# A change to a kernel

A Trainium2 kernel in raw Bass. Each change is traced through the code before it is run; then its result is given, and at the end why.

## The inputs

From the reference program:

~~~python
D_MODEL = 2048
BATCH = 1
SEQ = 256
DEPTH = 1
PLE_DIM = 256
GDN_HEADS = 8
GDN_DK = 128
GDN_DV = 128
GDN_CONV = 4
GDN_CHUNK = 64
MOBA_HEADS = 8
MOBA_DH = 128
MOBA_BLOCK = 256
MOBA_TOPK = 3
MOBA_Q_BLOCK = 64
D_FF = -(-8 * D_MODEL // (3 * 256)) * 256
RMS_EPS = 1e-6
GDN_QK_W = GDN_HEADS * GDN_DK
GDN_V_W = GDN_HEADS * GDN_DV
MOBA_W = MOBA_HEADS * MOBA_DH
MIX_W = GDN_V_W + MOBA_W
IN_SPLITS = (GDN_QK_W, GDN_QK_W, GDN_V_W, GDN_V_W, GDN_HEADS, GDN_HEADS, MOBA_W, MOBA_W, MOBA_W)
IN_W = sum(IN_SPLITS)
CONV_W = 2 * GDN_QK_W + GDN_V_W
kernel_name = "hybrid_gdn_moba_parallel_heads"
_drawn_inputs = setup_inputs
def setup_inputs(seed: int = 0) -> dict:
    key = jax.random.key(seed)
    ks = jax.random.split(key, 20)
    f32 = jnp.float32
    nrm = lambda k, shape, s: jax.random.normal(k, shape, f32) * s
    gain = lambda k, shape: 1.0 + 0.02 * jax.random.normal(k, shape, f32)
    dt = jnp.exp(jax.random.uniform(ks[6], (DEPTH, GDN_HEADS), f32, np.log(1e-3), np.log(1e-1)))
    return {
        "x": jax.random.normal(ks[0], (BATCH, SEQ, D_MODEL), f32),
        "p": jax.random.normal(ks[1], (DEPTH, BATCH, SEQ, PLE_DIM), f32),
        "attn_norm": gain(ks[2], (DEPTH, D_MODEL)),
        "w_in": nrm(ks[3], (DEPTH, D_MODEL, IN_W), D_MODEL ** -0.5),
        "conv_w": nrm(ks[4], (DEPTH, CONV_W, GDN_CONV), GDN_CONV ** -0.5),
        "A_log": jnp.log(jax.random.uniform(ks[5], (DEPTH, GDN_HEADS), f32, 1.0, 16.0)),
        "dt_bias": dt + jnp.log(-jnp.expm1(-dt)),
        "gdn_norm": gain(ks[7], (DEPTH, GDN_DV)),
        "q_norm": gain(ks[8], (DEPTH, MOBA_DH)),
        "k_norm": gain(ks[9], (DEPTH, MOBA_DH)),
        "w_o": nrm(ks[10], (DEPTH, MIX_W, D_MODEL), MIX_W ** -0.5),
        "ffn_norm": gain(ks[11], (DEPTH, D_MODEL)),
        "w_gate": nrm(ks[12], (DEPTH, D_MODEL, D_FF), D_MODEL ** -0.5),
        "w_up": nrm(ks[13], (DEPTH, D_MODEL, D_FF), D_MODEL ** -0.5),
        "w_down": nrm(ks[14], (DEPTH, D_FF, D_MODEL), D_FF ** -0.5),
        "ple_norm": gain(ks[15], (DEPTH, D_MODEL)),
        "w_ple_gate": nrm(ks[16], (DEPTH, D_MODEL, D_MODEL), D_MODEL ** -0.5),
        "w_ple_proj": nrm(ks[17], (DEPTH, PLE_DIM, D_MODEL), PLE_DIM ** -0.5),
    }
def setup_inputs(seed=0):
    import zlib
    import numpy as np
    out = dict(_drawn_inputs(seed))
    spreads = {}
    factors = {'attn_norm': 4.014,
     'gdn_norm': 7.059,
     'q_norm': 8.0,
     'k_norm': 8.0,
     'ffn_norm': 12.793,
     'ple_norm': 200.0,
     'p': 8.0,
     'w_ple_gate': 8.0,
     'w_ple_proj': 8.0}
    for name, (base, spread) in spreads.items():
        noise = np.random.default_rng([zlib.crc32(name.encode()), seed]).standard_normal(out[name].shape)
        drawn = base * np.exp(spread * noise) if base else spread * noise
        out[name] = __import__('jax').numpy.asarray(drawn.astype(out[name].dtype))
    for name, factor in factors.items():
        out[name] = (out[name] * factor).astype(out[name].dtype)
    return out
~~~

## The kernel

This version passes the check below. Parts that the changes do not touch are left out, as marked.

~~~python
from contextlib import ExitStack
import concourse.bass as bass
from concourse import mybir
ALU = mybir.AluOpType
ACT = mybir.ActivationFunctionType
AX_X = mybir.AxisListType.X
F32 = mybir.dt.float32
F32R = mybir.dt.float32r
P = 128
TOK = 256
NT = TOK // P
D = 2048
KT = D // P
CB = 512
FF = 5632
HEADS = 8
HG = 4
PLE = 256
CONV = 4
EPS = 1e-6
BANKS = 4
RING = 4
KU = 2
LEAD = 3
CHAN = 3 * HEADS
C_Z, C_BA, C_MOBA = 3 * HEADS * P, 4 * HEADS * P, 4 * HEADS * P + 2 * HEADS
LEVELS = 7
NEG = -1e30
UPB = KT // KU
U_PP, B_PP = 0, 0
U_QKV, B_QKV = U_PP + 4, 4
U_Z, B_Z = U_QKV + 6 * UPB, 10
U_MIX, B_MIX = U_Z + 2 * UPB, 12
U_WO, B_WO = U_MIX + 6 * UPB, 18
FF_A, FF_B = 6, 5
U_GUA, B_GUA = U_WO + 4 * UPB, 22
U_DA, B_DA = U_GUA + FF_A * 2 * UPB, 22 + 2 * FF_A
U_GUB, B_GUB = U_DA + 4 * (FF_A * 4 // KU), B_DA + 4
U_DB, B_DB = U_GUB + FF_B * 2 * UPB, B_GUB + 2 * FF_B
U_PG, B_PG = U_DB + 4 * (FF_B * 4 // KU), B_DB + 4
UNITS = U_PG + 4 * UPB
assert not any(u % RING for u in (U_QKV, U_Z, U_MIX, U_WO, U_GUA, U_DA, U_GUB, U_DB, U_PG))
QKV_BLOCKS = [(kind, half) for half in range(2) for kind in range(3)]
H2 = P // 2
SPLIT_STEPS = {f"{n}{l}" for n in "YZ" for l in range(1, LEVELS - 1)} | {f"TT{LEVELS - 2}"}
LATER = {"o_s": "o", "o_n": "o", "rest": "gcrow", "m_sq": "mT", "m_n": "mT"}
def chunk_steps(b):
    steps = ["q_tok", "k_tok", "gcrow", "v_tok", "rest", "gramQ", "gramA"]
    for l in range(1, LEVELS - 1):
        steps += [f"Y{l}", f"Z{l}"]
    steps += [f"TT{LEVELS - 2}", f"Y{LEVELS - 1}", "ZT"]
    if b % 2:
        steps += ["ks", "u", "qs", "o", "rest", "o_s", "rest", "o_n", "rest", "ogT"]
    else:
        steps += ["u", "S", "o", "rest", "o_s", "rest", "rest", "o_n", "rest", "ogT"]
    return [(s, b) for s in steps]
def plan():
    first = [("p", 0)]
    gates = [("baT", 0), ("ba", 0), ("gc", 0)]
    even, odd = chunk_steps(0) + chunk_steps(2), chunk_steps(1) + chunk_steps(3)
    lag = 2
    pairs = [(odd[i - lag:i - lag + 1] if i >= lag else []) + even[i:i + 1] for i in range(len(odd) + lag)]
    at = {u: [[], []] for u in range(UNITS)}
    at[U_PP][1].append(("gains", 0))
    for g in range(KT // 2):
        at[U_QKV - 1 + g // 4][g // 2 % 2].append(("x", g))
    at[U_QKV + 3][1].append(("taps", 0))
    slots = [U_QKV + n * UPB + j for n in range(3, 6) for j in range(4, UPB)] + list(range(U_Z + 4, U_WO - 4))
    for n, steps in enumerate(pairs):
        at[slots[n * len(slots) // len(pairs)]][1] += steps
    for j in range(4):
        for t in range(NT):
            u = U_MIX + (1 + j) * UPB + 2 + t
            at[u][1].append(("m_sq", 2 * j + t))
            at[u + 2][1].append(("m_n", 2 * j + t))
            at[u + 3 + t][0].append(("mT", 2 * j + t))
    for i, u in enumerate((U_WO - 9, U_WO - 6, U_WO - 3, U_WO)):
        for k in range(2):
            at[u][k].append(("sc", 2 * i + k))
            at[u + 2][k].append(("pT", 2 * i + k))
            at[u + 4][k].append(("pv", 2 * i + k))
    for n in range(4):
        for g in range(2):
            at[U_WO + (n + 1) * UPB + 2][g].append(("hA", 2 * n + g))
            at[(U_DB + (n + 1) * (FF_B * 4 // KU) if n < 3 else U_PG) + 3][g].append(("hB", 2 * n + g))
    order = first + [s for u in range(U_QKV + UPB) for k in at[u] for s in k] + gates
    order += [s for u in range(U_QKV + UPB, UNITS) for k in at[u] for s in k]
    position = {s: n for n, s in enumerate(order)}
    last_read, uses, banks = [-1] * BANKS, [0] * BANKS, {}
    for n, (s, b) in enumerate(order):
        if s not in LATER:
            for key in [(s, b)] + ([(s + "+", b)] if s in SPLIT_STEPS else []):
                i = last_read.index(min(last_read))
                banks[key] = i, uses[i]
                uses[i] += 1
                last_read[i] = position[s, b]
    banks.update({(s, b): banks[LATER[s], b] for s, b in order if s in LATER})
    return first, at, banks
def build(nc, A):
    FIRST, AT, BANK_OF = plan()
    with ExitStack() as ctx:
        place = [16512]
        def sb(name, shape, dtype=F32, at=None):
            size = 4
            for n in shape[1:]:
                size *= n
            where = place[0] if at is None else at
            if at is None:
                place[0] += (size + 31) // 32 * 32
            return nc.alloc_sbuf_tensor_at(name, shape, dtype, offset=where)
        def sem(name):
            return ctx.enter_context(nc.semaphore(name))
        def bank(name):
            return ctx.enter_context(nc.psum_tensor(name, [P, CB], F32))
        xT_hi = sb("xT_hi", [P, KT, TOK], F32R)
        xT_lo = sb("xT_lo", [P, KT, TOK], F32R)
        raw = [sb(f"raw{i}", [P, KU, CB]) for i in range(RING)]
        w_hi = [sb(f"w_hi{i}", [P, KU, CB], F32R) for i in range(RING)]
        w_lo = [sb(f"w_lo{i}", [P, KU, CB], F32R) for i in range(RING)]
        mix = place[0]
        KIB = 1024
        place[0] += 64 * KIB
        ch = sb("ch", [P, CHAN, TOK], at=mix)
# ... lines 124 to 128 left out
        G = [{n: sb(f"{n}{c}", [P, HG, P], at=mix + (40 + 12 * c + 2 * i) * KIB) for i, n in enumerate(names)}
# ... lines 130 to 136 left out
        gate_s = [sb(f"gate_s{t}", [P, CB], at=mix + (48 + 2 * t) * KIB) for t in range(NT)]
# ... lines 138 to 152 left out
        pp = sb("pp", [P, NT, D], at=res + 16 * KIB)
# ... lines 154 to 169 left out
        NROW = 3 * KT + 3
        rows = sb("rows", [NROW, P])
        gains = sb("gains", [P, NROW + 2])
        G_ATTN, G_FFN, G_PLE, G_GDN, G_Q, G_K = 0, KT, 2 * KT, 3 * KT, 3 * KT + 1, 3 * KT + 2
        G_QS, G_OG = NROW, NROW + 1
# ... lines 175 to 190 left out
        h_s, h_ms, h_rs = ([sb(f"{n}{i}", [P, NT]) for i in range(2)] for n in ("h_s", "h_ms", "h_rs"))
        pair = [[bank(f"pair{i}{t}") for t in range(2)] for i in range(2)]
        bg = [bank(f"bg{i}") for i in range(BANKS)]
        raw_landed = [sem(f"raw_landed{i}") for i in range(RING)]
        hi_ready, lo_ready, unit_used = sem("hi_ready"), sem("lo_ready"), sem("unit_used")
        pair_free = [sem("pair_free0"), sem("pair_free1")]
        bank_full = [sem(f"bank_full{i}") for i in range(BANKS)]
        bank_free = [sem(f"bank_free{i}") for i in range(BANKS)]
        x_landed, p_landed = [[sem(f"x_landed{t}{q}") for q in range(2)] for t in range(NT)], sem("p_landed")
        x_again = [sem(f"x_again{n}") for n in range(4)]
        small_landed, rows_landed, ba_landed = sem("small_landed"), sem("rows_landed"), sem("ba_landed")
        masks_ready, consts_ready, out_landed = sem("masks_ready"), sem("consts_ready"), sem("out_landed")
        x_sq, x_rstd, x_scaled = [sem("x_sq0"), sem("x_sq1")], sem("x_rstd"), sem("x_scaled")
        x_part, taps_landed = sem("x_part"), sem("taps_landed")
        gain_s, x_hi, p_hi, ba_hi, ba_lo = sem("gain_s"), sem("x_hi"), sem("p_hi"), sem("ba_hi"), sem("ba_lo")
        tap3, taps, conv_sig = sem("tap3"), sem("taps"), sem("conv_sig")
        beta_ready, dt_dve, dt_act, g_ready, egc_ready = (
            sem(n) for n in ("beta_ready", "dt_dve", "dt_act", "g_ready", "egc_ready"))
        q_sum, q_mean, k_sq, k_sum, k_mean, len_ready, fac_ready, ftri_ready = (
            sem(n) for n in ("q_sum", "q_mean", "k_sq", "k_sum", "k_mean", "len_ready", "fac_ready", "ftri_ready"))
        gtri_ready, gap_ready, exp_ready, decay_ready, kd_ready, join_mid, tt0 = (
            sem(n) for n in ("gtri_ready", "gap_ready", "exp_ready", "decay_ready", "kd_ready", "join_mid", "tt0"))
        t_ready = [sem("t_ready0"), sem("t_ready1")]
        r_ready, o_sq, o_sum, o_rstd, o_scaled, og_ready, og_hi_ready = (
            sem(n) for n in ("r_ready", "o_sq", "o_sum", "o_rstd", "o_scaled", "og_ready", "og_hi_ready"))
        z_sig, m_sq, m_sum, m_rstd, mn_ready = (sem(n) for n in ("z_sig", "m_sq", "m_sum", "m_rstd", "mn_ready"))
        max_ready, exp_done, rsum_ready, p_ready, om_hi_ready = (
            sem(n) for n in ("max_ready", "exp_done", "rsum_ready", "p_ready", "om_hi_ready"))
        h_sq, h_sum, h_rstd, h_hi = sem("h_sq"), sem("h_sum"), sem("h_rstd"), sem("h_hi")
        gate_sig, act_hi_ready = sem("gate_sig"), sem("act_hi_ready")
        ff_full, ff_free = [sem("ff_full0"), sem("ff_full1")], [sem("ff_free0"), sem("ff_free1")]
        pg_mul, out_ready = sem("pg_mul"), sem("out_ready")
        def where(step):
            i, use = BANK_OF[step]
            return bg[i], i, use
        def wait_full(eng, step):
            _, i, use = where(step)
            eng.wait_ge(bank_full[i], use + 1)
        def wait_read(eng, step):
            _, i, use = where(step)
            eng.wait_ge(bank_free[i], use + 1)
        def read_out(step, instruction):
            instruction.then_inc(bank_free[where(step)[1]], 1)
        def halves(ap):
            return ap[:, 0:HG * H2].rearrange("p (h n) -> p h n", h=HG)
        def over_heads_half(ap):
            return ap.unsqueeze(1).to_broadcast([P, HG, H2])
        def wait_full_both(eng, step, b):
            wait_full(eng, (step, b))
            wait_full(eng, (step + "+", b))
        def heads(ap):
            return ap.rearrange("p (h n) -> p h n", h=HG)
        def over_cols(ap):
            return ap.unsqueeze(2).to_broadcast([P, HG, P])
        def over_heads(ap):
            return ap.unsqueeze(1).to_broadcast([P, HG, P])
        def wait_block(eng, last_unit):
            eng.wait_ge(unit_used, last_unit + 1)
        def wait_pair_read(eng, block):
            eng.wait_ge(pair_free[block % 2], 2 * (block // 2 + 1))
        w_in = A["w_in"][0].rearrange("(k p) n -> p k n", p=P)
        w_o = A["w_o"][0].rearrange("(k p) n -> p k n", p=P)
# ... lines 253 to 258 left out
        out_d = A["out"][0].rearrange("(t p) n -> p t n", p=P)
        block = ctx.enter_context(nc.Block())
        @block.sync
        def _(sp):
            def load(u, j, w, k, col):
                if not isinstance(u, int) or u >= RING:
                    sp.wait_ge(lo_ready, u - (RING - 1))
                sp.dma_start(raw[j % RING][:], w[:, k:k + KU, bass.ds(col, CB)]).then_inc(raw_landed[j % RING], 16)
            def load_x(t):
                for q in range(2):
                    cs = slice(q * (D // 2), (q + 1) * (D // 2))
                    sp.dma_start(h[:, t, cs], x_d[:, t, cs]).then_inc(x_landed[t][q], 16)
            sp.dma_start(p_in[:], A["p"][0, 0].rearrange("(t p) n -> p t n", p=P)).then_inc(p_landed, 16)
            for b in range(4):
                load(U_PP + b, b, w_pp, 0, b * CB)
                if b in (1, 2):
                    load_x(b - 1)
            for j in range(6 * UPB):
                kind, half = QKV_BLOCKS[j // UPB]
                load(U_QKV + j, j, w_in, KU * (j % UPB), kind * HEADS * P + half * CB)
                if j == 2:
                    sp.dma_start(tap_rows[:], A["conv_w"][0].rearrange("(m p) j -> m (p j)", p=P)).then_inc(taps_landed, 16)
                    sp.dma_start(a_log[:], A["A_log"].to_broadcast([P, HEADS])).then_inc(small_landed, 16)
                    sp.dma_start(dt_b[:], A["dt_bias"].to_broadcast([P, HEADS])).then_inc(small_landed, 16)
                if j == 3:
                    sp.dma_start(wba_raw[:], w_in[:, :, C_BA:C_MOBA]).then_inc(ba_landed, 16)
            for j in range(2 * UPB):
                load(U_Z + j, j, w_in, KU * (j % UPB), C_Z + j // UPB * CB)
            with sp.Fori(0, 3) as i:
                for j in range(2 * UPB):
                    load(i * (2 * UPB) + (U_MIX + j), j, w_in, KU * (j % UPB), i * (2 * CB) + (C_MOBA + j // UPB * CB))
            for b in range(4):
                for j in range(UPB):
                    load(U_WO + b * UPB + j, j, w_o, KU * j, b * CB)
            for u0, u1, n, at in ((U_GUA, U_DA, FF_A, 0), (U_GUB, U_DB, FF_B, FF_A)):
                with sp.Fori(0, n) as i:
                    for j in range(2 * UPB):
                        w = w_gate if j < UPB else w_up
                        load(i * (2 * UPB) + (u0 + j), j, w, KU * (j % UPB), i * CB + at * CB)
                per = n * 4 // KU
                with sp.Fori(0, 2) as i:
                    for j in range(2 * per):
                        load(i * (2 * per) + (u1 + j), j, w_down, at * 4 + KU * (j % per),
                             i * (2 * CB) + j // per * CB)
            with sp.Fori(0, 2) as i:
                for j in range(2 * UPB):
                    load(i * (2 * UPB) + (U_PG + j), j, w_pg, KU * (j % UPB), i * (2 * CB) + j // UPB * CB)
            for b in range(3):
                sp.wait_ge(out_ready, NT * (b + 1))
                sp.dma_start(out_d[:, :, b * CB:(b + 1) * CB], h[:, :, b * CB:(b + 1) * CB]).then_inc(out_landed, 16)
            for t in range(NT):
                sp.wait_ge(out_ready, NT * 3 + t + 1)
                sp.dma_start(out_d[:, t, 3 * CB:], h[:, t, 3 * CB:]).then_inc(out_landed, 16)
            sp.wait_ge(out_landed, 16 * (3 + NT))
        @block.gpsimd
        def _(pool):
            g = nc.gpsimd
            n = 0
            def mask(ins):
                nonlocal n
                n += 1
                ins.then_inc(masks_ready, 1)
                pool.wait_ge(masks_ready, n)
            mask(g.memset(half[:], -0.5))
            mask(g.memset(root[:], 0.5))
            mask(g.memset(ones[:], 1.0))
            mask(g.memset(ident[:], 0.0))
            g.affine_select(out=ident[:], in_=ident[:], compare_op=ALU.not_equal, fill=1.0, base=0,
                            pattern=[[-1, P]], channel_multiplier=1).then_inc(consts_ready, 1)
            def rstd(out, mid, ss, scale, eps, done, count):
                g.tensor_scalar(mid, ss, scale, eps, ALU.mult, ALU.add).then_inc(done, 1)
                pool.wait_ge(done, 2 * count + 1)
                g.tensor_tensor(out, mid, half[:, 0:mid.shape[1]], ALU.pow).then_inc(done, 1)
            for t in range(NT):
                pool.wait_ge(x_sq[t], 1)
                rstd(x_rs[:, t:t + 1], x_ms[:, t:t + 1], x_ss[:, t:t + 1], 1.0 / D, EPS, x_rstd, t)
            mask(g.affine_select(out=triu[:], in_=ones[:], compare_op=ALU.is_ge, fill=0.0, base=0,
                                 pattern=[[1, P]], channel_multiplier=-1))
# ... lines 337 to 360 left out
            def post(step, b):
                c, hg = b % 2, b // 2
                B = G[c]
                hs = slice(HG * hg, HG * hg + HG)
                if step == "q_tok":
                    pool.wait_ge(q_sum, b + 1)
                    g.tensor_tensor(B["Y"][:], over_heads(triu[:]), over_cols(sc["g"][:, c, hs]),
                                    ALU.mult).then_inc(gtri_ready, 1)
                elif step == "k_tok":
                    pool.wait_ge(k_mean, b + 1)
                    g.tensor_tensor(k_len[c][:], k_ms[c][:], root[:, 0:HG], ALU.pow).then_inc(len_ready, 1)
                    pool.wait_ge(fac_ready, 2 * (b + 1))
                    pool.wait_ge(q_sum, b + 1)
                    g.tensor_tensor(B["T"][:], over_heads(triu[:]), over_cols(k_fac[c][:]),
                                    ALU.mult).then_inc(ftri_ready, 1)
                elif step == "gcrow":
                    pool.wait_ge(exp_ready, b + 1)
                    pool.wait_ge(ftri_ready, b + 1)
                    g.tensor_tensor(B["Y"][:], B["Y"][:], B["T"][:], ALU.mult).then_inc(decay_ready, 1)
                    if not c:
                        wait_read(pool, ("k_tok", b))
                        pool.wait_ge(decay_ready, b + 1)
                        g.tensor_tensor(B["KD"][:], B["KD"][:], B["Y"][:, :, P - 1:P].to_broadcast([P, HG, P]),
                                        ALU.mult).then_inc(kd_ready, 1)
                elif step == "m_sq":
                    pool.wait_ge(m_sum, b + 1)
                    rstd(m_rs[c][:], m_ms[c][:], m_ss[c][:], 1.0 / P, EPS, m_rstd, b)
                elif step == "o_s":
                    pool.wait_ge(o_sum, 2 * (b + 1))
                    g.tensor_tensor(o_rs[c][:], o_ms[c][:], half[:, 0:HG], ALU.pow).then_inc(o_rstd, 1)
# ... lines 391 to 399 left out
        def _(pe):
            mm, tp = nc.tensor.matmul, nc.tensor.transpose
            def use(u):
                pe.wait_ge(lo_ready, u + 1)
            def k_tile(j, kk, hi, lo, banks, first, last):
                wh, wl = w_hi[j % RING][:, kk, :], w_lo[j % RING][:, kk, :]
                for t in range(NT):
                    ts = slice(t * P, t * P + P)
                    mm(banks[t][:], hi[:, ts], wh, start=first, stop=False)
                    mm(banks[t][:], hi[:, ts], wl, start=False, stop=False)
                    m = mm(banks[t][:], lo[:, ts], wh, start=False, stop=last)
                return m
            def k_tile_ba(k, bk):
                o = bk[0:2 * HEADS, 0:TOK]
                mm(o, wba_hi[:, k, :], xT_hi[:, k, :], start=(k == 0), stop=False)
                mm(o, wba_lo[:, k, :], xT_hi[:, k, :], start=False, stop=False)
                return mm(o, wba_hi[:, k, :], xT_lo[:, k, :], start=False, stop=(k == KT - 1))
# ... lines 417 to 574 left out
            for b in range(4):
# ... lines 576 to 578 left out
                for k in range(KU):
                    last = k_tile(b, k, pT_hi[:, k, :], pT_lo[:, k, :], pair[b % 2], k == 0, k == KU - 1)
                    if k == KU - 1:
                        last.then_inc(unit_used, 1)
                    for s in AT[U_PP + b][k]:
                        burst(s)
            for n in range(6):
# ... lines 586 to 590 left out
                for j in range(UPB):
                    u = U_QKV + n * UPB + j
                    use(u)
                    for kk in range(KU):
# ... lines 595 to 607 left out
                        if kk == KU - 1:
                            last.then_inc(unit_used, 1)
                        for s in AT[u][kk]:
                            burst(s)
                    if n == 2 and j in (1, 5):
                        burst(("ba" if j == 1 else "gc", 0))
                if n == 1:
                    ba.then_inc(bank_full[i], 1)
            def straight(u0, b0, blocks, per, hi_lo, behind_3=None):
                for b in range(blocks):
                    pe.wait_ge(pair_free[(b0 + b) % 2], 2 * ((b0 + b) // 2))
                    for j in range(per):
                        u = u0 + b * per + j
                        use(u)
                        for kk in range(KU):
                            k = KU * j + kk
                            hi, lo = hi_lo(b, k)
                            last = k_tile(u, kk, hi, lo, pair[(b0 + b) % 2], k == 0, k == KU * per - 1)
                            if kk == KU - 1:
                                last.then_inc(unit_used, 1)
                            for s in AT[u][kk]:
                                burst(s)
                        if behind_3 and b == 0 and j == 3:
                            behind_3()
            straight(U_Z, B_Z, 8, UPB, lambda b, k: (xT_hi[:, k, :], xT_lo[:, k, :]))
            def mixed(b, k):
                if b == 0 and k in (0, HG):
                    for c in range(2):
                        wait_read(pe, ("ogT", k // HG * 2 + c))
                if b == 0 and k >= HEADS:
                    wait_read(pe, ("pv", k - HEADS))
                if k < HEADS:
                    return og_hi[:, k, :], og_lo[:, k, :]
                return om_hi[:, k - HEADS, :], om_lo[:, k - HEADS, :]
            straight(U_WO, B_WO, 4, UPB, mixed)
            def turn_act():
                for q in range(2):
                    for kk in range(2):
                        for t in range(NT):
                            cs = slice((2 * q + kk) * P, (2 * q + kk + 1) * P)
                            m = tp(bg[q][:, kk * TOK + t * P:kk * TOK + t * P + P], act_s[t][:, cs], ident[:])
                    m.then_inc(ff_full[q], 1)
            def gate_up(i, u0, b0, n0, peeled):
                for j in range(2 * UPB):
                    use(i * (2 * UPB) + (u0 + j))
                    bl = j // UPB
                    if j % UPB == 0:
                        pe.wait_ge(pair_free[bl], i * 2 + b0)
                    for kk in range(KU):
                        k = KU * (j % UPB) + kk
                        if peeled and n0 == 0 and k in (0, 12):
                            for g in (range(6) if k == 0 else (6, 7)):
                                wait_read(pe, ("hA", g))
                        last = k_tile(j, kk, xT_hi[:, k, :], xT_lo[:, k, :], pair[bl], k == 0, k == KT - 1)
                        if kk == KU - 1:
                            last.then_inc(unit_used, 1)
                        if peeled:
                            for s in AT[u0 + j][kk]:
                                burst(s)
                    if j == 3 and not peeled:
                        pe.wait_ge(pair_free[1], i * 2 + b0)
                        turn_act()
            for n, n0, ug, ud, bgt, bd in ((FF_A, 0, U_GUA, U_DA, B_GUA, B_DA), (FF_B, FF_A, U_GUB, U_DB, B_GUB, B_DB)):
                gate_up(0, ug, bgt, n0, True)
                with pe.Fori(1, n) as i:
                    gate_up(i, ug, bgt, n0, False)
                def turn_last():
                    pe.wait_ge(pair_free[1], bd)
                    turn_act()
                def activations(b, k):
                    if b == 0 and k in (0, 4 * (n - 1)):
                        for q in range(2):
                            pe.wait_ge(ff_free[q], n0 + (n if k else n - 1))
                    return actT_hi[:, k, :], actT_lo[:, k, :]
                straight(ud, bd, 4, n * 4 // KU, activations, turn_last)
            def normed(b, k):
                if b == 0 and k in (0, 12):
                    for g in (range(6) if k == 0 else (6, 7)):
                        wait_read(pe, ("hB", g))
                return xT_hi[:, k, :], xT_lo[:, k, :]
            straight(U_PG, B_PG, 4, UPB, normed)
        @block.scalar
        def _(act):
            f = nc.scalar.activation
            act.wait_ge(masks_ready, 1)
            f(warm[:], half[:, 0:1], ACT.Square)
            act.dma_start(rows[0:KT, :], A["attn_norm"][0].rearrange("(k p) -> k p", p=P)).then_inc(rows_landed, 16)
            act.dma_start(rows[KT:2 * KT, :], A["ffn_norm"][0].rearrange("(k p) -> k p", p=P)).then_inc(rows_landed, 16)
            act.dma_start(rows[2 * KT:3 * KT, :], A["ple_norm"][0].rearrange("(k p) -> k p", p=P)).then_inc(rows_landed, 16)
            for i, n in enumerate(("gdn_norm", "q_norm", "k_norm")):
                act.dma_start(rows[3 * KT + i:3 * KT + i + 1, :], A[n]).then_inc(rows_landed, 16)
            def split(u, j):
                act.wait_ge(raw_landed[j % RING], (u - j % RING) * (16 // RING) + 16)
                if not isinstance(u, int) or u >= RING:
                    act.wait_ge(unit_used, u - (RING - 1))
                f(w_hi[j % RING][:], raw[j % RING][:], ACT.Copy).then_inc(hi_ready, 1)
            def post(step, b):
                bk, i, use_n = where((step, b))
                bh = heads(bk[:])
                c, hg = b % 2, b // 2
                ts = slice(c * P, c * P + P)
                B = G[c]
                hs = slice(HG * hg, HG * hg + HG)
                s = (step, b)
                if step == "gains":
                    wait_full(act, s)
                    f(gains[:, 0:NROW], bk[:, 0:NROW], ACT.Copy).then_inc(gain_s, 1)
                    f(gains[:, G_OG:G_OG + 1], bk[:, G_GDN:G_GDN + 1], ACT.Copy, scale=float(P) ** 0.5).then_inc(gain_s, 1)
                    read_out(s, f(gains[:, G_QS:G_QS + 1], bk[:, G_Q:G_Q + 1], ACT.Copy, scale=float(P) ** -0.5))
                    wait_read(act, s)
                    act.wait_ge(gain_s, 2)
                elif step in ("x", "hA", "hB"):
                    col = {"x": G_ATTN, "hA": G_FFN, "hB": G_PLE}[step]
                    wait_full(act, s)
                    for kk in range(2):
                        k = 2 * b + kk
                        f(xT_hi[:, k, :], bk[:, kk * TOK:(kk + 1) * TOK], ACT.Copy,
                          scale=gains[:, col + k:col + k + 1]).then_inc(x_hi, 1)
                elif step == "p":
                    wait_full(act, s)
# ... lines 728 to 735 left out
                elif step == "ba":
                    wait_full(act, s)
                    f(sc["beta"][:], bk[:, 0:4 * HEADS].rearrange("p (t n) -> p t n", t=NT)[:, :, 0:HEADS],
                      ACT.Sigmoid).then_inc(beta_ready, 1)
                    act.wait_ge(small_landed, 32)
                    f(exp_a[:], a_log[:], ACT.Exp).then_inc(dt_act, 1)
                    act.wait_ge(dt_dve, 2)
                    f(sc["dt_exp"][:], sc["dt_abs"][:], ACT.Exp, scale=-1.0).then_inc(dt_act, 1)
                    act.wait_ge(dt_act, 2)
                    f(sc["dt_ln"][:], sc["dt_exp"][:], ACT.Ln, bias=1.0).then_inc(dt_act, 1)
# ... lines 746 to 778 left out
                elif step == "ogT":
                    wait_full(act, s)
                    f(og_hi[:, hs, ts], bh, ACT.Copy, scale=gains[:, G_OG:G_OG + 1]).then_inc(og_hi_ready, 1)
                elif step == "m_sq":
                    j = b // 2
# ... lines 784 to 786 left out
                    else:
                        act.wait_ge(m_sum, b - 1)
                    f(sq[c][:], pair[(B_MIX + j) % 2][c][:], ACT.Square).then_inc(m_sq, 1)
                elif step == "mT":
                    wait_full(act, s)
# ... lines 792 to 807 left out
            def pp_end(b):
                wait_block(act, U_PP + b)
                f(pp[:, 0, b * CB:(b + 1) * CB], pair[b % 2][0][:], ACT.Copy).then_inc(pair_free[b % 2], 1)
            post("p", 0)
            split(0, 0)
# ... lines 813 to 819 left out
            act.wait_ge(x_rstd, 2)
            f(h[:, 0, :], h[:, 0, :], ACT.Copy, scale=x_rs[:, 0:1]).then_inc(x_scaled, 1)
            pp_end(1)
            split(3, 3)
# ... lines 824 to 831 left out
            def conv(n, u):
# ... lines 833 to 836 left out
                for m in range(4):
                    t0 = kind * HEADS + 4 * half + m
                    cs = slice(m % 2 * TOK, (m % 2 + 1) * TOK)
                    f(mn[m // 2][:, cs], pair[n % 2][m // 2][:, cs], ACT.Copy,
                      scale=convw[:, t0 * CONV + CONV - 1:t0 * CONV + CONV]).then_inc(tap3, 1)
                split(u, u)
                for q in range(2):
                    act.wait_ge(taps, n * 12 + (10 + 2 * q))
                    f(sq[q][:], mn[q][:], ACT.Sigmoid).then_inc(conv_sig, 1)
            def z_end(b):
                wait_block(act, U_Z + (b + 1) * UPB - 1)
                wait_pair_read(act, B_Z + b - 1)
                for t in range(NT):
                    f(sq[t][:], pair[(B_Z + b) % 2][t][:], ACT.Sigmoid).then_inc(z_sig, 1)
            split(U_QKV + LEAD - 1, LEAD - 1)
            for n in range(6):
# ... lines 853 to 868 left out
            def mix_end(b):
                wait_block(act, U_MIX + b * UPB + UPB - 1)
                n = B_MIX + b
                for t in range(NT):
                    f(mv[:, t, (b - 4) * CB:(b - 3) * CB], pair[n % 2][t][:], ACT.Copy).then_inc(pair_free[n % 2], 1)
            def res_end(last_unit, i, n):
                wait_block(act, last_unit)
                bno = (B_WO if i == 0 else B_DB) + n
                wait_pair_read(act, bno)
                for t in range(NT):
                    f(junk[:], h[:, t, n * CB:(n + 1) * CB], ACT.Square, accum_out=h_ss[i][:, t, n:n + 1]).then_inc(h_sq, 1)
                    act.wait_ge(h_sq, 8 * i + 2 * n + t + 1)
            for u in range(U_Z, U_GUA):
# ... lines 882 to 888 left out
                if u == U_WO + 5:
                    for s in (("pv", HEADS - 2), ("pv", HEADS - 1), ("ogT", 2), ("ogT", 3)):
                        wait_read(act, s)
                    for n in range(4):
                        cs = slice(n * CB, (n + 1) * CB)
                        act.dma_start(h[:, :, cs], x_d[:, :, cs]).then_inc(x_again[n], 16)
                if U_WO - 2 * UPB <= u < U_WO and (u + 1 - U_MIX) % UPB == 0:
                    mix_end((u - U_MIX) // UPB)
                elif U_WO <= u < U_GUA and (u + 1 - U_WO) % UPB == 0:
                    res_end(u, 0, (u - U_WO) // UPB)
            def turned(n, kt):
                for q in range(2):
                    act.wait_ge(ff_full[q], n + 1)
                    act.wait_ge(h_rstd, 2)
                    f(actT_hi[:, bass.ds(kt + 2 * q, 2), :], bg[q][:].rearrange("p (k n) -> p k n", k=2),
                      ACT.Copy).then_inc(act_hi_ready, 1)
            def gate_up(i, u0, b0, n0, peeled):
                for j in range(2 * UPB):
# ... lines 907 to 913 left out
                    if j == UPB - 1:
                        act.wait_ge(h_rstd, 2)
                        act.wait_ge(unit_used, i * (2 * UPB) + (u0 + UPB))
                        act.wait_ge(pair_free[1], i * 2 + b0)
                        for t in range(NT):
                            f(gate_s[t][:], pair[0][t][:], ACT.Sigmoid, scale=h_rs[0][:, t:t + 1]).then_inc(gate_sig, 1)
            for n, n0, ug, ud, bgt in ((FF_A, 0, U_GUA, U_DA, B_GUA), (FF_B, FF_A, U_GUB, U_DB, B_GUB)):
                gate_up(0, ug, bgt, n0, True)
                with act.Fori(1, n) as i:
                    gate_up(i, ug, bgt, n0, False)
                per = n * 4 // KU
                if n0 == 0:
                    for j in range(4 * per):
                        split(ud + j + LEAD, j + LEAD)
                        if j == 3:
                            turned(n0 + n - 1, 4 * (n - 1))
                else:
                    for j in range(4 * per):
                        split(ud + j + LEAD, j + LEAD)
                        if j == 3:
                            turned(n0 + n - 1, 4 * (n - 1))
                        for k in range(2):
                            for s in AT[ud + j][k]:
                                post(*s)
                        if (j + 1) % per == 0:
                            res_end(ud + j, 1, j // per)
            for u in range(U_PG, UNITS):
                if u + LEAD < UNITS:
                    split(u + LEAD, u + LEAD)
                for k in range(2):
                    for s in AT[u][k]:
                        post(*s)
                if u == U_PG + 4:
                    act.wait_ge(h_rstd, 4)
                if (u - U_PG + 1) % UPB == 0:
                    b = (u - U_PG) // UPB
                    wait_block(act, u)
                    if b:
                        act.wait_ge(out_ready, 2 * b)
                    for t in range(NT):
                        f(gate_s[t][:], pair[b % 2][t][:], ACT.Sigmoid, scale=h_rs[1][:, t:t + 1]).then_inc(pair_free[b % 2], 1)
        @block.vector
        def _(dve):
            v = nc.vector
            def split(u, j):
                dve.wait_ge(hi_ready, u + 1)
                v.tensor_tensor(w_lo[j % RING][:], raw[j % RING][:], w_hi[j % RING][:].bitcast(F32),
                                ALU.subtract).then_inc(lo_ready, 1)
            hi_base = {"x": 0, "hA": KT, "hB": 2 * KT}
            def flip(out, tile):
                return v.transpose(out[:].rearrange("p h n -> p (h n)"), tile[:].rearrange("p h n -> p (h n)"))
            def post(step, b):
                bk, i, use_n = where((step, b))
                bh = heads(bk[:])
                c, hg = b % 2, b // 2
                ts = slice(c * P, c * P + P)
                B = G[c]
                hs = slice(HG * hg, HG * hg + HG)
                s = (step, b)
                if step in ("x", "hA", "hB"):
                    col = {"x": G_ATTN, "hA": G_FFN, "hB": G_PLE}[step]
                    dve.wait_ge(x_hi, hi_base[step] + 2 * b + 2)
                    for kk in range(2):
                        k = 2 * b + kk
                        m = v.scalar_tensor_tensor(out=xT_lo[:, k, :], in0=bk[:, kk * TOK:(kk + 1) * TOK],
                                                   scalar=gains[:, col + k:col + k + 1],
                                                   in1=xT_hi[:, k, :].bitcast(F32), op0=ALU.mult, op1=ALU.subtract)
# ... lines 981 to 985 left out
                elif step == "ba":
# ... lines 987 to 997 left out
                    dve.wait_ge(dt_act, 3)
                    v.tensor_tensor(sc["dt_sum"][:], sc["dt_sum"][:], sc["dt_ln"][:], ALU.add).then_inc(dt_dve, 1)
                    dve.wait_ge(dt_dve, 3)
                    v.scalar_tensor_tensor(out=sc["g"][:], in0=sc["dt_sum"][:], scalar=-1.0,
# ... lines 1002 to 1006 left out
                elif step == "q_tok":
# ... lines 1008 to 1010 left out
                    v.tensor_scalar(q_ms[c][:], q_ss[c][:], float(P * P) * EPS, float(P * P) * EPS * EPS,
                                    ALU.mult, ALU.add).then_inc(q_mean, 1)
                elif step == "k_tok":
                    if c:
# ... lines 1015 to 1018 left out
                    dve.wait_ge(k_sum, b + 1)
                    v.tensor_scalar(k_ms[c][:], k_ss[c][:], EPS, None, ALU.add).then_inc(k_mean, 1)
                    dve.wait_ge(k_mean, b + 1)
                    v.reciprocal(k_inv[c][:], k_ms[c][:]).then_inc(fac_ready, 1)
# ... lines 1023 to 1090 left out
                elif step == "o_s":
# ... lines 1092 to 1094 left out
                    dve.wait_ge(o_sum, 2 * b + 1)
                    v.tensor_tensor(o_ms[c][:], o_ss[c][:], q_ms[c][:], ALU.add).then_inc(o_sum, 1)
                elif step == "o_n":
                    dve.wait_ge(o_rstd, b + 1)
# ... lines 1099 to 1102 left out
                elif step == "m_sq":
                    n = B_MIX + b // 2
                    dve.wait_ge(m_sq, b + 1)
                    if b >= 2:
                        wait_full(dve, ("mT", b - 2))
                    v.tensor_copy(mn[c][:], pair[n % 2][c][:]).then_inc(pair_free[n % 2], 1)
                    v.reduce_sum(m_ss[c][:], heads(sq[c][:]), AX_X).then_inc(m_sum, 1)
                elif step == "m_n":
# ... lines 1111 to 1120 left out
                elif step == "sc":
# ... lines 1122 to 1126 left out
                    for q, (lo, up) in enumerate(((0, P), (P, 3 * P))):
                        v.tensor_reduce(nmax[c][:, q:q + 1], pr[c][:, lo:up], AX_X, ALU.max, negate=True).then_inc(max_ready, 1)
                    dve.wait_ge(exp_done, 2 * (b + 1))
                    v.reciprocal(rsum[c][:], psum_p[c][:]).then_inc(rsum_ready, 1)
# ... lines 1131 to 1136 left out
            def pp_end(b):
                wait_block(dve, U_PP + b)
                v.tensor_copy(pp[:, 1, b * CB:(b + 1) * CB], pair[b % 2][1][:]).then_inc(pair_free[b % 2], 1)
            post("p", 0)
            split(0, 0)
# ... lines 1142 to 1149 left out
            dve.wait_ge(x_part, 2)
            v.tensor_tensor(x_ss[:, 1:2], x_half[:, 0:1], x_half[:, 1:2], ALU.add).then_inc(x_sq[1], 1)
            pp_end(1)
            split(3, 3)
# ... lines 1154 to 1163 left out
            def conv(n, u):
                kind, half = QKV_BLOCKS[n]
                done = 0
                for tap in (2, 1, 0):
# ... lines 1168 to 1170 left out
                    for m in range(4):
# ... lines 1172 to 1178 left out
                        v.scalar_tensor_tensor(out=o, in0=src, scalar=convw[:, t0 * CONV + tap:t0 * CONV + tap + 1], in1=o,
                                               op0=ALU.mult, op1=ALU.add).then_inc(taps, 1)
                        done += 1
                for q in range(2):
                    dve.wait_ge(conv_sig, n * 2 + (q + 1))
                    t0 = kind * HEADS + 4 * half + 2 * q
                    v.tensor_tensor(ch[:, t0:t0 + 2, :], mn[q][:].rearrange("p (m n) -> p m n", m=2),
                                    sq[q][:].rearrange("p (m n) -> p m n", m=2), ALU.mult).then_inc(pair_free[n % 2], 1)
            def z_end(b):
                for t in range(NT):
                    dve.wait_ge(z_sig, 2 * b + t + 1)
                    v.tensor_tensor(zg[:, t, b * CB:(b + 1) * CB], pair[(B_Z + b) % 2][t][:], sq[t][:],
                                    ALU.mult).then_inc(pair_free[(B_Z + b) % 2], 1)
            split(U_QKV + LEAD - 1, LEAD - 1)
            for n in range(6):
# ... lines 1194 to 1207 left out
            def res_end(last_unit, i, n):
                wait_block(dve, last_unit)
                bno = (B_WO if i == 0 else B_DB) + n
                if i == 0:
                    dve.wait_ge(x_again[n], 16)
                for t in range(NT):
                    o = h[:, t, n * CB:(n + 1) * CB]
                    v.tensor_tensor(o, o, pair[bno % 2][t][:], ALU.add).then_inc(pair_free[bno % 2], 1)
                if n == 3:
                    dve.wait_ge(h_sq, 8 * (i + 1))
                    v.reduce_sum(h_s[i][:], h_ss[i][:], AX_X).then_inc(h_sum, 1)
# ... lines 1219 to 1228 left out
            def turned(n, kt):
                for q in range(2):
                    dve.wait_ge(act_hi_ready, n * 2 + (q + 1))
                    ks = bass.ds(kt + 2 * q, 2)
                    v.tensor_tensor(actT_lo[:, ks, :], bg[q][:].rearrange("p (k n) -> p k n", k=2),
                                    actT_hi[:, ks, :].bitcast(F32), ALU.subtract).then_inc(ff_free[q], 1)
            def gate_up(i, u0, b0, n0, peeled):
                for j in range(2 * UPB):
# ... lines 1237 to 1243 left out
                    if j == UPB - 1:
                        dve.wait_ge(h_rstd, 2)
                        for t in range(NT):
                            dve.wait_ge(gate_sig, i * 2 + (2 * n0 + t + 1))
                            v.scalar_tensor_tensor(out=gate_s[t][:], in0=pair[0][t][:], scalar=h_rs[0][:, t:t + 1],
                                                   in1=gate_s[t][:], op0=ALU.mult, op1=ALU.mult).then_inc(pair_free[0], 1)
                    if j == 2 * UPB - 1:
                        dve.wait_ge(unit_used, i * (2 * UPB) + (u0 + 2 * UPB))
                        dve.wait_ge(pair_free[0], i * 2 + (b0 + 2))
                        for t in range(NT):
                            v.scalar_tensor_tensor(out=act_s[t][:], in0=pair[1][t][:], scalar=h_rs[0][:, t:t + 1],
                                                   in1=gate_s[t][:], op0=ALU.mult, op1=ALU.mult).then_inc(pair_free[1], 1)
            for n, n0, ug, ud, bgt in ((FF_A, 0, U_GUA, U_DA, B_GUA), (FF_B, FF_A, U_GUB, U_DB, B_GUB)):
                gate_up(0, ug, bgt, n0, True)
# ... lines 1258 to 1260 left out
                if n0 == 0:
                    for j in range(4 * per):
# ... lines 1263 to 1265 left out
                        if (j + 1) % per == 0:
                            b = j // per
                            wait_block(dve, ud + j)
                            for t in range(NT):
                                o = h[:, t, b * CB:(b + 1) * CB]
                                v.tensor_tensor(o, o, pair[b % 2][t][:], ALU.add).then_inc(pair_free[b % 2], 1)
                else:
                    for j in range(4 * per):
                        split(ud + j + LEAD, j + LEAD)
                        if j == 3:
                            turned(n0 + n - 1, 4 * (n - 1))
                        for k in range(2):
                            for s in AT[ud + j][k]:
                                post(*s)
                        if (j + 1) % per == 0:
                            res_end(ud + j, 1, j // per)
            for u in range(U_PG, UNITS):
                if u + LEAD < UNITS:
                    split(u + LEAD, u + LEAD)
                for k in range(2):
                    for s in AT[u][k]:
                        post(*s)
                if (u - U_PG + 1) % UPB == 0:
                    b = (u - U_PG) // UPB
                    cs = slice(b * CB, b * CB + CB)
                    n = B_PG + b
                    for t in range(NT):
                        dve.wait_ge(pair_free[n % 2], 2 * (n // 2) + t + 1)
                        v.tensor_tensor(gate_s[t][:], gate_s[t][:], pp[:, t, cs], ALU.mult).then_inc(pg_mul, 1)
                        dve.wait_ge(pg_mul, 2 * b + t + 1)
                        v.tensor_tensor(h[:, t, cs], h[:, t, cs], gate_s[t][:], ALU.add).then_inc(out_ready, 1)
_INS = ["x", "p", "attn_norm", "w_in", "conv_w", "A_log", "dt_bias", "gdn_norm", "q_norm", "k_norm",
        "w_o", "ffn_norm", "w_gate", "w_up", "w_down", "ple_norm", "w_ple_gate", "w_ple_proj"]
def kernel(**inputs):
    import numpy as _np
    import concourse.bacc as _bacc
    from concourse import mybir as _mybir
    from concourse.bass_utils import run_bass_kernel_spmd as _run
    nc = _bacc.Bacc("TRN2", target_bir_lowering=False, num_devices=1)
    arrays, args = {}, {}
    for name in _INS:
        a = _np.ascontiguousarray(inputs[name])
        arrays[f"in_{name}_dram"] = a
        args[name] = nc.dram_tensor(f"in_{name}_dram", a.shape, _mybir.dt.from_np(a.dtype), kind="ExternalInput").ap()
    args["out"] = nc.dram_tensor("out_0_dram", (1, TOK, D), _mybir.dt.float32, kind="ExternalOutput").ap()
    build(nc, args)
    r = _run(nc, [arrays], core_ids=[0])
    return r.results[0]["out_0_dram"]
~~~

## The check

Each version is built for the chip and then run in the instruction-level simulator with its race detector on. The run must end, and the outputs must be finite and agree with the reference within bounds. A version can fail by a data race, a semaphore race, a deadlock, NaN or inf, wrong values, a read of memory that it has not written, or a refusal by the build. The simulator fills memory that was never written with NaN and refuses most reads of bytes that still belong to an earlier tile.

## Change 1, to the kernel above

~~~diff
--- before.py
+++ after.py
@@ -96,6 +96,7 @@
                 last_read[i] = position[s, b]
     banks.update({(s, b): banks[LATER[s], b] for s, b in order if s in LATER})
     return first, at, banks
+LAST_PIECES = ((0, 0, CB), (1, 0, CB // 2), (1, CB // 2, CB))
 def build(nc, A):
     FIRST, AT, BANK_OF = plan()
     with ExitStack() as ctx:
@@ -219,7 +220,7 @@
         h_sq, h_sum, h_rstd, h_hi = sem("h_sq"), sem("h_sum"), sem("h_rstd"), sem("h_hi")
         gate_sig, act_hi_ready = sem("gate_sig"), sem("act_hi_ready")
         ff_full, ff_free = [sem("ff_full0"), sem("ff_full1")], [sem("ff_free0"), sem("ff_free1")]
-        pg_mul, out_ready = sem("pg_mul"), sem("out_ready")
+        pg_mul, out_ready, pg_full = sem("pg_mul"), sem("out_ready"), sem("pg_full")
         def where(step):
             i, use = BANK_OF[step]
             return bg[i], i, use
@@ -306,10 +307,10 @@
             for b in range(3):
                 sp.wait_ge(out_ready, NT * (b + 1))
                 sp.dma_start(out_d[:, :, b * CB:(b + 1) * CB], h[:, :, b * CB:(b + 1) * CB]).then_inc(out_landed, 16)
-            for t in range(NT):
-                sp.wait_ge(out_ready, NT * 3 + t + 1)
-                sp.dma_start(out_d[:, t, 3 * CB:], h[:, t, 3 * CB:]).then_inc(out_landed, 16)
-            sp.wait_ge(out_landed, 16 * (3 + NT))
+            for n, (t, lo, up) in enumerate(LAST_PIECES):
+                sp.wait_ge(out_ready, NT * 3 + n + 1)
+                sp.dma_start(out_d[:, t, 3 * CB + lo:3 * CB + up], h[:, t, 3 * CB + lo:3 * CB + up]).then_inc(out_landed, 16)
+            sp.wait_ge(out_landed, 16 * (3 + len(LAST_PIECES)))
         @block.gpsimd
         def _(pool):
             g = nc.gpsimd
@@ -685,7 +686,29 @@
                     for g in (range(6) if k == 0 else (6, 7)):
                         wait_read(pe, ("hB", g))
                 return xT_hi[:, k, :], xT_lo[:, k, :]
-            straight(U_PG, B_PG, 4, UPB, normed)
+            straight(U_PG, B_PG, 3, UPB, normed)
+            last_pair = pair[(B_PG + 3) % 2]
+            pe.wait_ge(pair_free[(B_PG + 3) % 2], 2 * ((B_PG + 3) // 2))
+            for j in range(UPB - RING):
+                u = UNITS - UPB + j
+                use(u)
+                for kk in range(KU):
+                    k = KU * j + kk
+                    last = k_tile(u, kk, xT_hi[:, k, :], xT_lo[:, k, :], last_pair, k == 0, k == KU * (UPB - RING) - 1)
+                last.then_inc(unit_used, 1)
+            for t, lo, up in LAST_PIECES:
+                ts = slice(t * P, t * P + P)
+                for j in range(UPB - RING, UPB):
+                    if t == 0:
+                        use(UNITS - UPB + j)
+                    for kk in range(KU):
+                        k = KU * j + kk
+                        wh, wl = w_hi[j % RING][:, kk, lo:up], w_lo[j % RING][:, kk, lo:up]
+                        o = last_pair[t][:, lo:up]
+                        mm(o, xT_hi[:, k, ts], wh, start=False, stop=False, skip_group_check=True)
+                        mm(o, xT_hi[:, k, ts], wl, start=False, stop=False, skip_group_check=True)
+                        last = mm(o, xT_lo[:, k, ts], wh, start=False, stop=(k == KT - 1), skip_group_check=True)
+                last.then_inc(pg_full, 1)
         @block.scalar
         def _(act):
             f = nc.scalar.activation
@@ -945,7 +968,13 @@
                         post(*s)
                 if u == U_PG + 4:
                     act.wait_ge(h_rstd, 4)
-                if (u - U_PG + 1) % UPB == 0:
+                if u == UNITS - 1:
+                    act.wait_ge(out_ready, 2 * 3)
+                    for n, (t, lo, up) in enumerate(LAST_PIECES):
+                        act.wait_ge(pg_full, n + 1)
+                        f(gate_s[t][:, lo:up], pair[(B_PG + 3) % 2][t][:, lo:up], ACT.Sigmoid,
+                          scale=h_rs[1][:, t:t + 1]).then_inc(pair_free[(B_PG + 3) % 2], 1)
+                elif (u - U_PG + 1) % UPB == 0:
                     b = (u - U_PG) // UPB
                     wait_block(act, u)
                     if b:
@@ -1287,13 +1316,14 @@
                         post(*s)
                 if (u - U_PG + 1) % UPB == 0:
                     b = (u - U_PG) // UPB
-                    cs = slice(b * CB, b * CB + CB)
                     n = B_PG + b
-                    for t in range(NT):
-                        dve.wait_ge(pair_free[n % 2], 2 * (n // 2) + t + 1)
-                        v.tensor_tensor(gate_s[t][:], gate_s[t][:], pp[:, t, cs], ALU.mult).then_inc(pg_mul, 1)
-                        dve.wait_ge(pg_mul, 2 * b + t + 1)
-                        v.tensor_tensor(h[:, t, cs], h[:, t, cs], gate_s[t][:], ALU.add).then_inc(out_ready, 1)
+                    pieces = LAST_PIECES if b == 3 else ((0, 0, CB), (1, 0, CB))
+                    for i, (t, lo, up) in enumerate(pieces):
+                        cs = slice(b * CB + lo, b * CB + up)
+                        dve.wait_ge(pair_free[n % 2], 2 * (n // 2) + i + 1)
+                        v.tensor_tensor(gate_s[t][:, lo:up], gate_s[t][:, lo:up], pp[:, t, cs], ALU.mult).then_inc(pg_mul, 1)
+                        dve.wait_ge(pg_mul, 2 * b + i + 1)
+                        v.tensor_tensor(h[:, t, cs], h[:, t, cs], gate_s[t][:, lo:up], ALU.add).then_inc(out_ready, 1)
 _INS = ["x", "p", "attn_norm", "w_in", "conv_w", "A_log", "dt_bias", "gdn_norm", "q_norm", "k_norm",
         "w_o", "ffn_norm", "w_gate", "w_up", "w_down", "ple_norm", "w_ple_gate", "w_ple_proj"]
 def kernel(**inputs):
~~~

### Trace

**Step 1. The diff, hunk by hunk.**
- `LAST_PIECES = ((0, 0, CB), (1, 0, CB // 2), (1, CB // 2, CB))`: three pieces, (t, lo, up) = (0, 0, 512), (1, 0, 256), (1, 256, 512).
- One new semaphore, `pg_full`.
- Sync queue: the last output goes out as three DMAs on `out_ready` 7, 8, 9, and the final wait counts 16 × 6.
- Tensor queue: `straight(U_PG, B_PG, 3, ...)`, then block 55 by hand. Its first four units run as before, and its last four run piece by piece into `last_pair`. Touches `w_hi`, `w_lo`, `unit_used`, `pg_full`.
- Scalar queue: at `u == UNITS - 1`, three sigmoids replace two. Touches `gate_s`, `pair_free[1]`.
- Vector queue: three pieces for b = 3. Touches `gate_s`, `pp`, `h`, `pg_mul`, `out_ready`.

**Step 2. Constants.** UPB = 8. U_QKV = 4, U_Z = 52, U_MIX = 68, U_WO = 116, U_GUA = 148, U_DA = 244, U_GUB = 292, U_DB = 372, U_PG = 412, UNITS = 444. B_PG = 52, so the last block is 55, on `pair[1]`. The old entry wait in `straight` for b = 3 was `pair_free[1] >= 2 * (55 // 2)` = 54. The new one is `2 * ((B_PG + 3) // 2)` = 54, the same.

**Step 3. Are bursts lost with the eighth block's loop?** The hand-written loop calls no `burst`. The latest entry in `plan` is `("hB", 6)` and `("hB", 7)` at U_PG + 3 = 415, inside the first block. Units 436 to 443 have empty lists, so nothing is dropped.

**Step 4. Ring slots and weights.** First four units: u = 436 to 439, `k_tile(u, ...)` takes u % 4 = 0 to 3, k = 0 to 7. Piece loop: j = 4 to 7, `w_hi[j % RING]` = slots 0 to 3, and units 440 to 443 also fall on slots 0 to 3. `use(UNITS - UPB + j)` waits for `lo_ready` 441 to 444 in the t = 0 piece. Later pieces read the same slots, and no unit beyond 443 is loaded or split, so nothing overwrites them. The weights are right.

**Step 5. Does a wait starve now that units 440 to 443 no longer raise `unit_used`?** The counter ends at 440. The scalar `split(443, ...)` waits for `u - (RING - 1)` = 440, which unit 439's increment gives. The old `wait_block(act, 443)` would need 444, but the new `if u == UNITS - 1` branch comes before the `elif` that holds it. The Vector loop over U_PG has no `wait_block`. No waiter is left short.

**Step 6. Accumulation.** Does closing at k = 7 and going on with `start=False` lose the sum? Both banks of `pair[1]` get `start=True` at k = 0 over all 512 columns, which sets the written bits there. The Trainium skill's page on PSUM states that the last-matmul flag has no observable effect and that a matmul without the first flag adds where the bit is set. Nothing between clears those banks, so k = 8 to 15 add. Each piece gets k = 8 to 15 with all three products. The values would be complete. `skip_group_check=True` is an argument whose handling is not printed; its name fits the reopened group.

**Step 7. Semaphore values downstream.** Scalar waits `out_ready` >= 6: Vector gives 2 per block for b = 0, 1, 2, and those six do not depend on block 55. `pg_full` goes 1, 2, 3, raised by Tensor alone. `pair_free[1]` stands at 54 and goes to 55, 56, 57; Vector waits 2 × 27 + i + 1 = 55, 56, 57. `pg_mul` stands at 6; waits are 7, 8, 9. `out_ready` goes to 7, 8, 9, matched by the Sync waits. `out_landed` reaches 16 × 6. No cycle and no ambiguous count.

**Step 8. SBUF slices.** Piece 2's sigmoid writes `gate_s[1][:, 256:512]` while Vector may still read columns 0 to 255 of it: disjoint bytes. Block 2's reads of `gate_s` are behind `out_ready` >= 6. Each output DMA reads h columns whose add raised `out_ready`. The `pp` and `h` slices are both 1536 + lo to 1536 + up. Sound.

**Step 9. The PSUM bank between pieces.** Is anything reading a bank that Tensor still writes?
- Piece 0 is `pair[1][0]`. After `pg_full` = 1, Scalar reads that bank while Tensor writes `pair[1][1]`. Those are separate allocations of [128, 512] fp32, 2 KiB each, hence separate banks. Clear.
- Piece 1 is `last_pair[1][:, 0:256]`. Its last matmul raises `pg_full` to 2, and Tensor goes straight to piece 2: `o = last_pair[1][:, 256:512]`, 4 units × 2 × 3 = 24 matmuls, with no wait before them (`use` is guarded by `if t == 0`).
- On `pg_full` >= 2 Scalar runs `f(gate_s[1][:, 0:256], pair[1][1][:, 0:256], ACT.Sigmoid, ...)`, a read of the same bank, over all 128 partitions, hence all four quadrants.

The bytes are disjoint, but does that suffice? The Trainium skill's PSUM page states that a Tensor write and a Scalar read in one bank and quadrant at once raise a collision even at disjoint columns of the bank, and that guarding must go by bank and quadrant, not address. Nothing orders the sigmoid of piece 1 against piece 2's matmuls: Tensor waits for no `pair_free[1]` value after 54.

**Step 10. Do they really overlap?** When `pg_full` reaches 2, Scalar has long finished the piece 0 sigmoid of 512 columns (by the ScalarE page's rate roughly 0.7 µs), since piece 1 is 24 matmuls of 256 columns, at least 2.5 µs. So the piece 1 sigmoid begins at once, with about 24 matmuls to the same bank still to run. The overlap happens on the ordinary schedule.

**Step 11. Does other printed code allow this pattern?** `z_end` and `m_sq` hand a bank from Scalar to Vector by semaphore; the `x` step makes Vector wait for both halves (`x_hi` at `2 * b + 2`); `SPLIT_STEPS` gives the second half its own key "+" and so its own use of a bank. None of these printed lines shows a Tensor write beside another engine's read in one bank.

**Step 12. Weighing.** Counts, slots, accumulation and output slices close. One fault stands: the sigmoid of columns 0 to 255 of `pair[1][1]` beside the matmuls into columns 256 to 511 of the same bank, unordered and overlapping on the ordinary schedule. The forecast is a PSUM bank conflict reported as a data race; the remaining doubt is whether the checker goes by bank or by bytes.

Verdict before the run: it fails with a data race (chance of passing: 12 in 100).

### Result

The version failed with a data race.

~~~text
PsumBankConflict: PSUM bank conflict (core 0): Activation READ(pair11) and the earlier PE WRITE(pair11) both use PSUM bank 3, partitions 0-31, and nothing orders them: the earlier instruction is PE instruction #6808 and engine Activation is only synchronized with PE instructions through #6789.
Prior Instruction I-7763 :  PE Matmult out=[dt.float32@pair11_set+256:[[512, 128], [1, 256]]] in=[dt.float32r@w_hi3_58_set+256:[[1024, 128], [1, 256]], dt.float32r@xT_hi_49_set+3712:[[4096, 128], [1, 128]]] start_tensor_calc=False stop_tensor_calc=False tile_size=(128, 128) tile_position=(0, 0) 
Current Instruction I-9416 : ACT Activation wait:S[pg_full]>=2 out=[dt.float32@gate_s1_89_set:[[512, 128], [1, 256]]] in=[dt.float32@pair11_set:[[512, 128], [1, 256]], 0, dt.float32@h_rs1_185_set+1:[[2, 128], [1, 1]], 0] func=ActivationFunctionType.Sigmoid  update:S[pair_free1]++1
~~~

## Trying a fix

Step 9 found this. I-9416, waiting on `pg_full` >= 2, reads columns 0 to 255 of `pair11`; I-7763 writes `pair11_set+256`, the third piece. Both use bank 3, and Activation knows PE only through #6789, before #6808. The third piece needs its own bank from k = 0.

~~~diff
--- before.py
+++ after.py
@@ -222,4 +222,5 @@
         ff_full, ff_free = [sem("ff_full0"), sem("ff_full1")], [sem("ff_free0"), sem("ff_free1")]
         pg_mul, out_ready, pg_full = sem("pg_mul"), sem("out_ready"), sem("pg_full")
+        last_banks = (pair[(B_PG + 3) % 2][0], pair[(B_PG + 3) % 2][1], bg[0])
         def where(step):
             i, use = BANK_OF[step]
@@ -688,5 +689,4 @@
                 return xT_hi[:, k, :], xT_lo[:, k, :]
             straight(U_PG, B_PG, 3, UPB, normed)
-            last_pair = pair[(B_PG + 3) % 2]
             pe.wait_ge(pair_free[(B_PG + 3) % 2], 2 * ((B_PG + 3) // 2))
             for j in range(UPB - RING):
@@ -695,7 +695,13 @@
                 for kk in range(KU):
                     k = KU * j + kk
-                    last = k_tile(u, kk, xT_hi[:, k, :], xT_lo[:, k, :], last_pair, k == 0, k == KU * (UPB - RING) - 1)
+                    for n, (t, lo, up) in enumerate(LAST_PIECES):
+                        ts = slice(t * P, t * P + P)
+                        wh, wl = w_hi[j % RING][:, kk, lo:up], w_lo[j % RING][:, kk, lo:up]
+                        o = last_banks[n][:, lo:up]
+                        mm(o, xT_hi[:, k, ts], wh, start=(k == 0), stop=False)
+                        mm(o, xT_hi[:, k, ts], wl, start=False, stop=False)
+                        last = mm(o, xT_lo[:, k, ts], wh, start=False, stop=False)
                 last.then_inc(unit_used, 1)
-            for t, lo, up in LAST_PIECES:
+            for n, (t, lo, up) in enumerate(LAST_PIECES):
                 ts = slice(t * P, t * P + P)
                 for j in range(UPB - RING, UPB):
@@ -705,8 +711,8 @@
                         k = KU * j + kk
                         wh, wl = w_hi[j % RING][:, kk, lo:up], w_lo[j % RING][:, kk, lo:up]
-                        o = last_pair[t][:, lo:up]
-                        mm(o, xT_hi[:, k, ts], wh, start=False, stop=False, skip_group_check=True)
-                        mm(o, xT_hi[:, k, ts], wl, start=False, stop=False, skip_group_check=True)
-                        last = mm(o, xT_lo[:, k, ts], wh, start=False, stop=(k == KT - 1), skip_group_check=True)
+                        o = last_banks[n][:, lo:up]
+                        mm(o, xT_hi[:, k, ts], wh, start=False, stop=False)
+                        mm(o, xT_hi[:, k, ts], wl, start=False, stop=False)
+                        last = mm(o, xT_lo[:, k, ts], wh, start=False, stop=(k == KT - 1))
                 last.then_inc(pg_full, 1)
         @block.scalar
@@ -973,5 +979,5 @@
                     for n, (t, lo, up) in enumerate(LAST_PIECES):
                         act.wait_ge(pg_full, n + 1)
-                        f(gate_s[t][:, lo:up], pair[(B_PG + 3) % 2][t][:, lo:up], ACT.Sigmoid,
+                        f(gate_s[t][:, lo:up], last_banks[n][:, lo:up], ACT.Sigmoid,
                           scale=h_rs[1][:, t:t + 1]).then_inc(pair_free[(B_PG + 3) % 2], 1)
                 elif (u - U_PG + 1) % UPB == 0:
~~~

Each piece now has a separate bank for all k, so no sigmoid reads a bank that Tensor writes. `bg[0]` is free: `normed` waits for the readers of all eight `hB` steps, and no burst follows U_PG + 3. Each group starts at k = 0 and stops at k = 15 over the same columns, so the skipped group check becomes unnecessary. Semaphore counts stay unchanged. The main risk is an unseen use of `bg[0]` or the restored group check. Chance of passing: 91 in 100.

The patched version passed the check.

The run confirms that order and values hold with three banks (it was not run on a chip); it does not test the group closed at k = 7 and reopened, which the patch removed. The patch cures the fault and keeps the overlap; it gives up one background bank and 512-column matmuls for t = 1 in units 436 to 439. "The third piece needs its own bank" is too strong: a Tensor wait for `pair_free[1]` >= 56 before that piece would also order it.

## Why change 1 failed

The deciding rule is that a Tensor write and a Scalar read must be ordered per bank and quadrant, not per byte; the Trainium skill's page on PSUM states it. Before the change, `wait_block(act, u)` held the sigmoids until all of block 55's matmuls had finished.

A chip would be harmed when the two overlap: by that page, a collision error and mostly wrong data in the colliding read. Not run on a chip.

The trace in hindsight. Step 9 decided it. Step 3's question is worded wrongly: "the eighth block's loop" is the fourth and last block of the `U_PG` group, block 55; its conclusion holds, since the last bursts sit at unit 415.

Step 10 is an estimate: the message gives no times, so "with about 24 matmuls" still to run is unsettled; the matmul named is the 19th of 24. Step 6's values for a group closed and reopened stay unconfirmed, because the first run stopped at the bank conflict and the patched version keeps each group open until k = 15. The first result settles step 12's doubt: the checker goes by bank.

To carry over. When a change splits one PSUM tile into column pieces so that another engine reads one piece while Tensor still writes the next, check the order per bank and quadrant: disjoint columns of one bank give no protection.
